# A change to a kernel

A Trainium2 kernel in Tile. Each change is traced through the code before it is run; then its result is given, and at the end why.

## The inputs

From the reference program:

~~~python
D_MODEL = 1024
BATCH = 1
SEQ = 512
DEPTH = 2
CHUNK = 64
N_A = max(1, DEPTH // 2)
N_B = DEPTH - N_A
GDN_HEADS = 8
GDN_HEAD_DIM = 128
GDN_WIDTH = GDN_HEADS * GDN_HEAD_DIM
CONV_WIDTH = 4
SB_HEADS = 16
SB_HEAD_DIM = 64
SB_WIDTH = SB_HEADS * SB_HEAD_DIM
Q_BLOCK = 128
EPS = 1e-6
DEPTH_2 = 1
ATT_HEADS = 16
ATT_KV_HEADS = 2
ATT_HEAD_DIM = 64
WINDOW = 128
ROPE_DIM = ATT_HEAD_DIM // 4
ROPE_THETA = 500000.0
ML_HEADS = 8
ML_QK_DIM = 64
ML_V_DIM = 128
ML_CHUNK = 64
GATE_CAP = 15.0
PEER_HEADS = 8
PEER_KEY_DIM = 128
N_KEYS = 128
N_EXPERTS = N_KEYS * N_KEYS
PEER_TOPK = 16
PEER_TOKEN_BLOCK = 128
ATT_Q_W = ATT_HEADS * ATT_HEAD_DIM
ATT_KV_W = ATT_KV_HEADS * ATT_HEAD_DIM
ML_QK_W = ML_HEADS * ML_QK_DIM
ML_V_W = ML_HEADS * ML_V_DIM
IN_SPLITS = (ATT_Q_W, ATT_KV_W, ATT_KV_W, ML_QK_W, ML_QK_W, ML_V_W, ML_HEADS, ML_HEADS, ML_V_W, D_MODEL, D_MODEL)
IN_WIDTH = ATT_Q_W + 2 * ATT_KV_W + 2 * ML_QK_W + 2 * ML_V_W + 2 * ML_HEADS + 2 * D_MODEL
def setup_inputs(seed=0):
    out = dict(first_inputs(seed))
    for name, value in second_inputs(seed + 1).items():
        if name != "x":
            out[name + "_2"] = value
    return out
def setup_inputs(seed=0):
    import zlib
    import numpy as np
    out = dict(_drawn_inputs(seed))
    spreads = {}
    factors = {'norm_g': 3.134,
     'o_gain_a': 4.105,
     'kv_norm_g': 5.047,
     'b_ada_kv': 3.674,
     'k_gain': 8.0,
     'q_gain_b': 8.0,
     'ml_i_bias_2': 64.0,
     'q_norm_gain_2': 37.782,
     'k_norm_gain_2': 33.661,
     'attn_sinks_2': 64.0,
     'ml_out_norm_gain_2': 30.4,
     'norm1_gain_2': 2.878,
     'norm2_gain_2': 8.0}
    for name, (base, spread) in spreads.items():
        noise = np.random.default_rng([zlib.crc32(name.encode()), seed]).standard_normal(out[name].shape)
        drawn = base * np.exp(spread * noise) if base else spread * noise
        out[name] = __import__('jax').numpy.asarray(drawn.astype(out[name].dtype))
    for name, factor in factors.items():
        out[name] = (out[name] * factor).astype(out[name].dtype)
    return out
~~~

## The kernel

This version passes the check below. Parts that the changes do not touch are left out, as marked.

~~~python
import math
from contextlib import ExitStack, contextmanager
import numpy as np
import concourse.bass as bass
import concourse.tile as tile
from concourse import mybir
from concourse._compat import with_exitstack
F32 = mybir.dt.float32
F32R = mybir.dt.float32r
I32 = mybir.dt.int32
U32 = mybir.dt.uint32
BF16 = mybir.dt.bfloat16
AF = mybir.ActivationFunctionType
ALU = mybir.AluOpType
AX = mybir.AxisListType
P = 128
T = 512
D = 1024
KC = D // P
NT = T // P
EPS = 1e-6
NEG = -float(2.0 ** 100)
# ... lines 23 to 28 stand in the diff
        self._dump = dump
        self.const = ctx.enter_context(tc.tile_pool(name="const", bufs=1))
        self.xp = ctx.enter_context(tc.tile_pool(name="xp", bufs=1))
        self.psst = ExitStack()
        self.ps = self.psst.enter_context(tc.tile_pool(name="ps", bufs=2, space=bass.MemoryType.PSUM))
# ... lines 34 to 41 left out
    def ring(self, blocks, raw, split, part=KC):
# ... lines 43 to 47 left out
    def pj(self):
# ... lines 49 to 53 left out
        return self.ps.tile([P, 512], F32, tag="pj", name=f"pj{self.uid}")
    def psum(self, stack, **bufs):
        self.uid += 1
        self.pp = stack.enter_context(self.tc.tile_pool(name=f"pp{self.uid}", bufs=1, space=bass.MemoryType.PSUM))
        self.pbufs = bufs
        self.tag = next(iter(bufs))
    def pg(self, tag=None):
        self.uid += 1
        tag = tag or self.tag
        return self.pp.tile([P, 512], F32, tag=tag, name=f"{tag}{self.uid}", bufs=self.pbufs[tag])
# ... lines 64 to 75 left out
    def split(self, h, l, src, ea=None, eb=None):
        nc = self.nc
        if ea is None:
            nc.scalar.activation(h, src, AF.Copy)
        else:
            ea.tensor_copy(h, src)
        return (eb or nc.vector).tensor_tensor(l, src, h.bitcast(F32), op=ALU.subtract)
    def mm3(self, out, lh, ll, rh, rl, start, stop):
        mm = self.nc.tensor.matmul
        mm(out, lh, rh, start=start, stop=False)
        mm(out, lh, rl, start=False, stop=False)
        mm(out, ll, rh, start=False, stop=stop)
# ... lines 88 to 91 left out
    def rsqrt(self, pool, src, shape, scale, name, bufs=None):
        nc = self.nc
        n = math.prod(shape)
        v = pool.tile([P, n], F32, tag=f"rv{n}", name=f"rv_{name}", **({} if bufs is None else {"bufs": bufs}))
# ... lines 96 to 98 left out
    def rows_of(self, cols, psum=None):
# ... lines 100 to 109 left out
        self.ident, self.ones, sel = self.load_const(const, ("id", "one", "sel"))
        self.selr = const.tile([P, 16], F32R, name="selr")
        nc.vector.tensor_copy(self.selr, sel[:, :16])
    def col(self, name, i=0, n=None):
        o, w = COLS[name]
        if n is None:
            return self.cols[:, o:o + w]
        return self.cols[:, o + i:o + i + n]
# ... lines 118 to 128 left out
    def ada(self, pool, w, j, bias, out, off=False):
        nc = self.nc
        self.uid += 1
        raw = pool.tile([P, D], F32, tag="ada", name=f"ada{self.uid}")
# ... lines 133 to 140 left out
    def rstd(self, pool, xT, name, psum=None):
# ... lines 142 to 165 left out
        n = pool.tile([P, T], F32, tag=tag, name=f"n_{name}{k}", **({} if bufs is None else {"bufs": bufs}))
# ... lines 167 to 173 left out
    def in_order(self):
        tc, bb = self.tc, self.nc.cur_bb.bb
        n = len(bb.instructions)
        yield
        last = None
        for i in list(bb.instructions)[n:]:
            if i.engine == mybir.EngineType.PE:
                if last is not None:
                    tc.add_manual_dep(i, last.name, mybir.DependencyInfo(
                        mybir.DependencyClass.NoSync, mybir.DependencyReason.DATA), reason="in_order")
                last = i
    def wtile(self, w, j0, n=2, ks=slice(0, KC)):
# ... lines 186 to 189 left out
            raw = self.wr.tile([P, KC, P], F32, tag="raw", name=f"wr{self.uid}_{j}")
# ... lines 191 to 193 left out
        def at(k):
            f = k // self.part
            if f not in parts:
                fs = slice(max(f * self.part, ks.start), min((f + 1) * self.part, ks.stop))
                wh = self.ws.tile([P, self.blocks, self.part, P], F32R, tag="wh", name=f"wh{self.uid}")
                wl = self.ws.tile([P, self.blocks, self.part, P], F32R, tag="wl", name=f"wl{self.uid}")
                o = slice(fs.start - f * self.part, fs.stop - f * self.part)
                for j, raw in enumerate(raws):
                    self.split(wh[:, j, o], wl[:, j, o], raw[:, fs], eb=nc.gpsimd if self.uid % 9 else nc.vector)
                parts[f] = wh, wl
            wh, wl = parts[f]
# ... lines 205 to 210 stand in the diff
            at = self.wtile(w, j0 + g, n, ks)
            if self.part == KC:
                for k in range(ks.start, ks.stop):
                    at(k)
            for j in range(n):
                p = self.pj()
# ... lines 217 to 224 stand in the diff
            at = self.wtile(w, j0 + g, n)
            for i2 in range(0, NT, 2):
                p = self.pj()[:, :2 * n * P].rearrange("p (i c) -> p i c", i=2)
                for i in range(2):
# ... lines 229 to 235 stand in the diff
        for i in range(NT):
            for k in range(KC):
                self.mm3(p[:, i * 16:(i + 1) * 16], H[:, k, i * P:(i + 1) * P], L[:, k, i * P:(i + 1) * P],
                         w16[0][:, k], w16[1][:, k], k == 0, k == KC - 1)
        cb(p[:, :NT * 16].rearrange("p (i c) -> p i c", i=NT))
    def residual(self, w, act, gate, x_in, x_out, scratch=None, parts=(slice(0, KC),)):
        nc = self.nc
        held = {}
        def cb(j, p, first, last):
            src = x_in(j) if first else held.pop(j)
            out = x_out[:, j] if last else src
            if gate is None:
                nc.vector.tensor_tensor(out, src, p, op=ALU.add)
            else:
                nc.vector.scalar_tensor_tensor(out, p, gate[:, j:j + 1], src, op0=ALU.mult, op1=ALU.add)
            held[j] = out
            if last:
                held["sq"] = self.square(out, src if scratch is None else scratch(j), held.get("sq"), nc.vector)
        for ks in parts:
# ... lines 255 to 264 left out
_layout_cols([("norm_g", 16), ("b_ada", 48), ("kv_norm_g", 8), ("b_ada_kv", 16),
              ("conv_w", 96), ("o_gain", 1), ("k_gain", 1), ("q_gain", 1),
# ... lines 267 to 277 stand in the diff
    S1, S2, S3, R1 = (3, 4), (6, 2), (3, 4), 3
    def gdn(self):
# ... lines 280 to 284 left out
        with ExitStack() as st:
            self.ring(1, self.RAW, self.SB_, self.PART)
            self.psum(st, n=2, v0=1, v1=1, s0=1, s1=1)
            hp = st.enter_context(tc.tile_pool(name="g_h", bufs=1))
            rw = st.enter_context(tc.tile_pool(name="g_rows", bufs=1))
# ... lines 290 to 296 left out
            rt = rts.enter_context(tc.tile_pool(name="g_rt", bufs=1))
            with tc.tile_pool(name="g_t", bufs=2) as tmp, tc.tile_pool(name="g_ada0", bufs=self.A0) as ap0:
# ... lines 299 to 309 left out
                for k in range(KC):
# ... lines 311 to 321 left out
                    for cb, (p, raw) in first.items():
                        if k % 2 == 0:
                            parts[cb] = [tmp.tile([P, 2, P], F32R, tag=f"w0{s}", name=f"w0{s}{cb}_{k}", bufs=self.WB) for s in "hl"]
# ... lines 325 to 334 left out
            G, beta, beg, kd, t1, t2, rm = (rt.tile([8, T], F32, name=f"r_{n}") for n in ("G", "beta", "beg", "kd", "t1", "t2", "rm"))
# ... lines 336 to 359 left out
            gcol = rw.tile([P, 4, NT, 8], F32, name="gcol")
            nc.vector.tensor_copy(gcol, pc[:, :4 * NT * 8].rearrange("p (q i h) -> p q i h", q=4, i=NT))
            rr = rw.tile([P, T], F32R, name="rr")
# ... lines 363 to 447 left out
    def gdn_head(self, hd, h, q, k, v, z, gcol, rows, oT):
        nc = self.nc
        dcm, strm, lvs, lv0t = self.masks
        mm = nc.tensor.matmul
# ... lines 452 to 489 left out
        nc.gpsimd.tensor_tensor(B, A, strm.unsqueeze(1).to_broadcast([P, NT, P]), op=ALU.mult)
        for i2 in range(0, NT, 2):
# ... lines 492 to 508 left out
        nc.vector.tensor_tensor(vb, v4(p), rk.unsqueeze(2).to_broadcast([P, NT, P]), op=ALU.mult)
# ... lines 510 to 516 left out
        X, XT = new(f"X{v}", [NT, P], 2), new(f"XT{v}", [NT, P])
        nc.gpsimd.tensor_tensor(X, B, bc(lv0t), op=ALU.mult)
        nc.gpsimd.tensor_tensor(XT, Ls, bc(lvs[0]), op=ALU.mult)
        nc.vector.tensor_tensor(X, bc(self.ident), X, op=ALU.subtract)
        nc.vector.tensor_tensor(XT, bc(self.ident), XT, op=ALU.subtract)
        for lv in range(1, 6):
            Lm = new(f"Lm{v}", [NT, P])
            nc.gpsimd.tensor_tensor(Lm, Ls, bc(lvs[lv]), op=ALU.mult)
            if lv > 1:
# ... lines 526 to 528 left out
                XT = new(f"XT{v}", [NT, P])
# ... lines 530 to 540 left out
            X = X2
# ... lines 542 to 555 left out
        for c in range(T // 64):
            i, b = divmod(c, 2)
            pr, qr = slice(b * 64, b * 64 + 64), slice(64 - b * 64, 128 - b * 64)
# ... lines 559 to 577 left out
        for _ in range(2):
# ... lines 579 to 581 left out
        nc.gpsimd.tensor_tensor(o, o, r.unsqueeze(2).to_broadcast([P, NT, P]), op=ALU.mult)
# ... lines 583 to 586 left out
class Sb(Gdn):
    def headnorm(self, pool, name, gain, out, after=None, swap=None):
        nc = self.nc
        xs = {}
        def cb(g, n, i2, p):
            w = 2 * n
            x = pool.tile([P, T], F32, tag="nsq", name=f"nsq_{name}{g}_{i2}", bufs=3)[:, :w * 128]
            x = x.rearrange("p (i a b) -> p i a b", i=2, b=64)
            pv = p.rearrange("p i (a b) -> p i a b", b=64)
            nc.scalar.activation(x, pv, AF.Square)
            ss = pool.tile([P, 2, w], F32, tag=f"nss{w}", name=f"nss_{name}{g}_{i2}")
            nc.vector.tensor_reduce(ss, x, axis=AX.X, op=ALU.add)
            r = self.rsqrt(pool, ss.rearrange("p i a -> p (i a)"), [2 * w], 1.0 / 64, f"{name}{g}_{i2}")
            r = r.rearrange("p (i a) -> p i a", i=2).unsqueeze(3).to_broadcast([P, 2, w, 64])
            nc.vector.tensor_tensor(x, pv, r, op=ALU.mult)
# ... lines 602 to 609 stand in the diff
                    for t2 in range(0, NT, 2):
                        src = xs[t2][:, :, 2 * j:2 * j + 2]
                        if which:
                            sw = pool.tile([P, 2, 2, 64], F32, tag="nsw", name=f"nsw_{name}{g}_{t2}")
                            for e in range(2):
                                nc.gpsimd.tensor_copy(sw[:, :, e], src[:, :, 1 - e])
                            src = sw
                        for i in range(2):
                            t0 = (t2 + i) * P
                            nc.tensor.transpose(pT[:, t0:t0 + P], src[:, i].rearrange("p a b -> p (a b)"), self.ident)
                    nc.scalar.activation(swap if which else out(g + j), pT, AF.Copy, scale=gain)
        return cb
    def sb(self, x1):
        nc, tc, a = self.nc, self.tc, self.a
        with ExitStack() as st:
# ... lines 625 to 628 left out
            kv = st.enter_context(tc.tile_pool(name="s_kv", bufs=1))
            wk = st.enter_context(tc.tile_pool(name="s_wk", bufs=2))
            big = lambda tag, name: hp.tile([P, KC, T], F32R, tag=tag, name=name)
            kH, kL, hH, hL = big("kH", "kH"), big("kL", "kL"), big("hH1", "hH1"), big("hL1", "hL1")
            idr, sbm, nui = self.load_const(kv, ("id", "sbm", "nui"), F32R)
# ... lines 634 to 637 left out
            sk, sc = kv.tile([P, KC], F32, name="sck"), kv.tile([P, KC], F32, name="sc1")
            nc.vector.scalar_tensor_tensor(sk, self.modk[:, 8:16], 1.0, self.col("kv_norm_g"), op0=ALU.add, op1=ALU.mult)
            nc.vector.scalar_tensor_tensor(sc, self.mod1[:, 8:16], 1.0, self.col("norm_g", 8, 8), op0=ALU.add, op1=ALU.mult)
            qg = kv.tile([P, 1], F32, name="qg8")
            nc.vector.tensor_scalar(qg, self.col("q_gain"), 0.125, None, op0=ALU.mult)
            self.spare = self.SPARE_SB.split()
            self.modnorm(wk, x1, r, sk, self.modk[:, :8], kH, kL, "lk", "q1", 4)
            self.modnorm(wk, x1, r, sc, self.mod1[:, :8], hH, hL, "l1", "q1", 4)
            kT = kv.tile([P, KC, T], F32, name="kT")
# ... lines 647 to 653 stand in the diff
                t = z[j] = wk.tile([P, T], F32, tag="z1", name=f"z1_{j}", bufs=3)
                nc.vector.tensor_scalar(t, p, -80.0, None, op0=ALU.max)
                nc.scalar.activation(t, t, AF.Exp, scale=-1.0)
                nc.scalar.activation(t, t, AF.Ln, bias=1.0)
                nc.scalar.activation(t, t, AF.Exp, scale=-1.0)
                nc.vector.tensor_tensor(t, t, p, op=ALU.mult)
            q = {}
            def query(j):
                q[j] = wk.tile([P, T], F32, tag="q1", name=f"q1_{j}", bufs=4)
                return q[j]
            for j2 in range(0, 8, 2):
                self.proj_tok(a["w_in_b"], j2, 2, (hH, hL), self.headnorm(wk, f"q{j2}", qg, lambda j: query(j2 + j)))
                self.proj_T(a["w_in_b"], 8 + j2, 2, (hH, hL), lambda j, p: silu_z(j2 + j, p))
                for j in (j2, j2 + 1):
                    po = self.sb_pair(wk, j, kT[:, j], q[j], v, idr, sbm, nui, nones)
# ... lines 669 to 674 left out
    def sb_pair(self, wk, j, kT, qT, v, idr, sbm, nui, nones):
        nc = self.nc
        mm = nc.tensor.matmul
# ... lines 678 to 700 left out
        for n in names:
            e = int(n[1])
            for b in {"a": (0,), "b": (1, 3), "c": (2,)}[n[0]]:
                for b2 in range(b, NT):
                    m = nui if b2 == b else nones
                    R = reg(bank, e, b)[:, (b2 - b) * P:]
                    for s in (sH, sL):
                        mm(R, m, reg(s, e, b2), start=False, stop=True, skip_group_check=True)
            wt[n] = wk.tile([P, bank[n].shape[1]], F32, tag="spc" if n[0] == "c" else "sp", name=f"wt{n}_{j}",
                            bufs=2 if n[0] == "c" else self.SP)
            nc.scalar.activation(wt[n], bank[n], AF.Exp)
        po = self.pg()
        with self.in_order():
            for b in range(NT):
                for e in range(2):
                    h = 2 * j + e
                    mm(po[half[e], b * P:], v[:, b, h * 64:(h + 1) * 64], reg(wt, e, b), start=b == 0, stop=b == NT - 1)
        return po
# ... lines 719 to 725 stand in the diff
        pi = pool.tile([P, NT], I32, name="pos_i")
        nc.sync.dma_start(pi, self.a["pos"])
# ... lines 728 to 730 left out
        nc.vector.tensor_tensor(ang, pf.unsqueeze(2).to_broadcast([P, NT, 8]),
                                self.col("invf").unsqueeze(1).to_broadcast([P, NT, 8]), op=ALU.mult)
# ... lines 733 to 749 left out
    def rope(self, pool, cos, sin, gain, w):
        nc = self.nc
        def after(x, i2):
            g = gain.unsqueeze(1).unsqueeze(1).to_broadcast([P, 2, w, 64])
            nc.gpsimd.tensor_tensor(x, x, g, op=ALU.mult)
            c = cos[:, i2:i2 + 2].unsqueeze(2).to_broadcast([P, 2, w, 8])
            s = sin[:, i2:i2 + 2].unsqueeze(2).to_broadcast([P, 2, w, 8])
            t = pool.tile([P, 4, 2, w, 8], F32, tag=f"rope{w}", name="rope_t")
            x1, x2 = x[:, :, :, 0:8], x[:, :, :, 8:16]
            for k, (u, v) in enumerate(((x1, c), (x2, s), (x2, c), (x1, s))):
                nc.vector.tensor_tensor(t[:, k], u, v, op=ALU.mult)
# ... lines 761 to 824 stand in the diff
        nc.sync.dma_start(w16[0], a["w16_in"])
        self.split(w16[1], w16[2], w16[0])
        p = self.pg()
# ... lines 828 to 830 left out
        rt = rw
        rest = [rows[:8, k] for k in range(KC)]
        row = lambda n, w=T: rest.pop() if w == T else rt.tile([8, w], F32, name=f"m_{n}")
        bias = rt.tile([8, 2], F32, name="m_bias")
# ... lines 835 to 837 left out
        nc.scalar.activation(av, pi, AF.Tanh, bias=bias[:, 0:1], scale=1.0 / 15)
        nc.scalar.activation(f, pf, AF.Tanh, bias=bias[:, 1:2], scale=1.0 / 15)
        nc.vector.tensor_scalar(f, f, 15.0, None, op0=ALU.mult)
        nc.scalar.activation(t, f, AF.Abs)
        nc.scalar.activation(t, t, AF.Exp, scale=-1.0)
        nc.scalar.activation(t, t, AF.Ln, bias=1.0)
# ... lines 844 to 869 left out
        nc.scalar.activation(b, b, AF.Exp, scale=-2.0)
# ... lines 871 to 876 left out
        gcol = rw.tile([P, 3, NT, 8], F32, name="mcol")
        nc.vector.tensor_copy(gcol, pc[:, :3 * NT * 8].rearrange("p (q i h) -> p q i h", q=3, i=NT))
        rr = rw.tile([P, T], F32R, name="mrr")
# ... lines 880 to 882 left out
        selp = rw.tile([P, 4, 2, 64], F32R, name="selp")
# ... lines 884 to 886 left out
    def mlstm_pair(self, wk, j, qT, kT, mv, gcol, rr, selp, dcm, mo, hH, hL):
        nc = self.nc
        mm = nc.tensor.matmul
# ... lines 890 to 894 left out
        for e in range(2):
            pr = slice(e * 64, e * 64 + 64)
# ... lines 897 to 906 left out
        PT, W = {}, {}
# ... lines 908 to 916 left out
        with self.in_order():
            for i in range(NT):
                for e in range(2):
                    pr = slice(e * 64, e * 64 + 64)
# ... lines 921 to 925 left out
        at = lambda i, e: num[(2 * i + e) // 3][:, (2 * i + e) % 3]
# ... lines 927 to 946 left out
        d2, ss = new("md2", [NT, 2]), new("mss", [NT, 2])
        o = new("mo_t", [2 * NT, P], 1)
        for g in range(0, 2 * NT, 3):
            n = min(3, 2 * NT - g)
            nc.scalar.activation(d2.rearrange("p i e -> p (i e)")[:, g:g + n], num[g // 3][:, :n, P], AF.Square)
            for k in range(g, g + n):
                nc.scalar.activation(o[:, k], num[g // 3][:, k - g, :P], AF.Square,
                                     accum_out=ss.rearrange("p i e -> p (i e)")[:, k:k + 1])
        nc.vector.tensor_tensor(d2, d2, gcol[:, 2, :, 2 * j:2 * j + 2], op=ALU.max)
        nc.vector.tensor_scalar(d2, d2, EPS, None, op0=ALU.mult)
        nc.vector.scalar_tensor_tensor(d2, ss, 1.0 / 128, d2, op0=ALU.mult, op1=ALU.add)
        d2 = d2.rearrange("p i e -> p (i e)")
# ... lines 959 to 970 left out
    def second(self, x):
        nc, tc, a = self.nc, self.tc, self.a
        w = a["w_in"]
        with ExitStack() as st:
# ... lines 975 to 979 left out
            mix = big("mix", "mix", F32)
            aH, aL = big("aH", "aH"), big("aL", "aL")
            dcm, = self.load_const(ct, ("dcm",))
            rw = st.enter_context(tc.tile_pool(name="m_rw", bufs=1))
            self.ring(2, 2, *self.S2)
            qk = st.enter_context(tc.tile_pool(name="m_qk", bufs=2))
            t = {}
            def mqk(j2):
# ... lines 988 to 995 stand in the diff
                wk = s1.enter_context(tc.tile_pool(name="c_wk", bufs=2))
                c1 = s1.enter_context(tc.tile_pool(name="c_c1", bufs=1))
                idr, wp, wc = self.load_const(c1, ("id", "wp", "wc"), F32R)
                wmask = c1.tile([P, 2, 2 * P], F32R, name="wmask")
                nc.vector.memset(wmask[:, 0, :P].bitcast(F32), NEG)
                nc.vector.tensor_copy(wmask[:, 1, :P], wp.bitcast(F32))
                for i in range(2):
                    nc.vector.tensor_copy(wmask[:, i, P:], wc.bitcast(F32))
                wmask = [wmask[:, i] for i in range(2)]
                cos, sin = self.rope_tables(c1)
                r = self.rstd(wk, x, "l2")
                self.spare = self.SPARE_2.split()
                self.modnorm(wk, x, r, self.col("norm1"), None, hH, hL, "l2", "qT", 4)
                kT, kTs = c1.tile([P, T], F32, name="kT2"), c1.tile([P, T], F32, name="kTs2")
# ... lines 1010 to 1041 stand in the diff
                self.mlgh = rw.tile([P, 8], F32, name="mlgh")
                nc.vector.tensor_scalar(self.mlgh, self.col("ml_gain"), 0.5, None, op0=ALU.mult)
                wk = s2.enter_context(tc.tile_pool(name="m_wk", bufs=2))
                gp = s2.enter_context(tc.tile_pool(name="c_g", bufs=8))
                self.proj_T(a["w_branch_attn"], 0, 8, (aH, aL),
                            lambda j, p: nc.vector.tensor_tensor(mix[:, j], mix[:, j], p, op=ALU.mult))
                mH, mL = big("aH", "mH"), big("aL", "mL")
# ... lines 1049 to 1053 left out
                g, todo = {}, list(range(KC))
                def space(j):
                    g[j] = gp.tile([P, T], F32, tag="gate", name=f"gate{j}")
# ... lines 1057 to 1071 stand in the diff
                    nc.gpsimd.tensor_tensor(mix[:, j], mix[:, j], g[j], op=ALU.add)
                self.proj_T(a["w_branch_mlstm"], 0, 8, (mH, mL), branch)
            self.dump("mix", mix)
            xH, xL = big("hH2", "xH"), big("hL2", "xL")
            for k in range(KC):
                self.split(xH[:, k], xL[:, k], mix[:, k])
            self.residual(a["w_out"], (xH, xL), None, lambda j: x[:, j], x, lambda j: mix[:, j])
            self.dump("x3", x)
        return x
class Peer(Second):
    NH, K = 8, 16
# ... lines 1083 to 1088 left out
    def peer(self, x, out, dense, sparse):
        nc, tc, a = self.nc, self.tc, self.a
        NH, K = self.NH, self.K
        ND = len(dense)
        N = ND * P
        i0, = sparse
        with ExitStack() as st:
            self.ring(2, 3, *self.S3)
            c = st.enter_context(tc.tile_pool(name="p_c", bufs=1))
            dram = st.enter_context(tc.tile_pool(name="p_dram", bufs=1, space=bass.MemoryType.DRAM))
# ... lines 1099 to 1113 stand in the diff
            with tc.tile_pool(name="p_t", bufs=2) as tmp:
                r = self.rstd(tmp, x, "l3")
                self.spare = self.SPARE_P.split()
                for k in range(KC):
                    n = tmp.tile([P, T], F32, tag="n", name=f"n_l3{k}")
                    nc.vector.scalar_tensor_tensor(n, x[:, k], self.col("norm2", k, 1), r, op0=ALU.mult, op1=ALU.mult)
                    self.split(nH[:, k], nL[:, k], n, eb=nc.gpsimd if k % 2 else nc.vector)
                    nc.tensor.transpose(xn[:, k * P:(k + 1) * P], n[:, i0 * P:(i0 + 1) * P], self.ident)
                self.proj_T(a["peer_w_query"], 0, 8, (nH, nL), lambda j, p: nc.scalar.copy(qT[:, j], p))
# ... lines 1123 to 1127 left out
            wk = s1.enter_context(tc.tile_pool(name="p_wk", bufs=1))
            wait = dram.tile([P, P, N], F32, name="wait")
            self.filled, self.share, self.due, self.dve = 0, 0.0, 0.0, 0.0
            self.gs, self.came = [], []
            def fill(share):
# ... lines 1133 to 1145 left out
            self.fill = fill
            gate, d1, d2 = self.peer_pick(wk, i0, qT, keys, small)
            g0 = c.tile([P, NH * K], F32, name="gate0")
            nc.gpsimd.tensor_copy(g0, gate)
            idx = c.tile([P, NH * K], I32, name="idx0")
            nc.vector.scalar_tensor_tensor(d1, d1, float(P), d2, op0=ALU.mult, op1=ALU.add)
            nc.vector.tensor_copy(idx, d1)
            n = NH * K
            self.gs = [(name, s) for name in ("down", "up") for s in range(n)]
            self.idx, self.gate0, self.xn, self.act0 = idx, g0, xn, c.tile([P, n], F32, name="act0")
# ... lines 1156 to 1162 stand in the diff
                self.gathered(*self.came.pop(0))
            s1.close()
            sx.close()
            self.psst.close()
            self.combine(st, x, dense, i0, G, out, wait)
# ... lines 1168 to 1175 left out
    def peer_pick(self, wk, i, qT, keys, small):
        nc = self.nc
        NH, K = self.NH, self.K
        new = lambda tag, shape, dt=F32, bufs=1: wk.tile([P] + shape, dt, tag=tag, name=f"{tag}_{i}", bufs=bufs)
        ts, ti = new("ts", [NH, 2, K], bufs=2), new("ti", [NH, 2, K], U32)
        for h4 in range(0, NH, 4):
            for p in range(2):
                pr = slice(p * 64, p * 64 + 64)
# ... lines 1184 to 1201 left out
        gate = new("gate", [NH, K], bufs=2)
        nc.vector.tensor_tensor(gate, best, best[:, :, 0:1].to_broadcast([P, NH, K]), op=ALU.subtract)
        nc.scalar.activation(gate, gate, AF.Exp)
        sm = new("gsum", [NH])
        nc.vector.tensor_reduce(sm, gate, axis=AX.X, op=ALU.add)
        nc.vector.reciprocal(sm, sm)
        nc.vector.tensor_tensor(gate, gate, sm.unsqueeze(2).to_broadcast([P, NH, K]), op=ALU.mult)
# ... lines 1209 to 1224 left out
        for half in range(2):
            hot = new("hot", [NH, K, K], BF16)
            nc.vector.tensor_tensor(hot.rearrange("p h k c -> p (h k) c"),
                                    place[:, half].rearrange("p h k -> p (h k)").unsqueeze(2).to_broadcast([P, NH * K, K]),
                                    small.unsqueeze(1).to_broadcast([P, NH * K, K]), op=ALU.is_equal)
            nc.vector.tensor_tensor(hot, hot, tif[:, :, half].unsqueeze(2).to_broadcast([P, NH, K, K]), op=ALU.mult)
            o = new(f"part{half}", [NH, K], bufs=2)
            n = K // 2
            while n > 1:
                nc.vector.tensor_tensor(hot[:, :, :, :n], hot[:, :, :, :n], hot[:, :, :, n:2 * n], op=ALU.add)
                n //= 2
# ... lines 1236 to 1242 stand in the diff
        p = self.pg("s")
        for z, s in enumerate((d1, d2, gate)):
# ... lines 1245 to 1262 stand in the diff
                for t4 in range(0, 8, 4):
                    pm = self.pg("m")
                    for t in range(4):
                        nc.tensor.matmul(pm[:, t * P:(t + 1) * P], one[:, t4 + t], two[:, t4 + t], start=True, stop=True)
                    nc.scalar.copy(stage[:, :, t8 + t4:t8 + t4 + 4], pm.rearrange("p (t j) -> p j t", t=4))
            nc.sync.dma_start(Gd[tg], stage)
        return Gd
    def gather(self, n, pool=None, vector=None):
        nc, tc = self.nc, self.tc
        behind = lambda ins: ExitStack() if ins is None else tc.issue_after(ins.ins)
        for _ in range(n):
# ... lines 1274 to 1289 left out
    def table(self, name, j, eb, raw=None):
        h = self.tab.tile([P, KC * P], F32R, tag="th", name=f"{name}h{j}")
        l = self.tab.tile([P, KC * P], F32R, tag="tl", name=f"{name}l{j}")
        raw = (self.raw if raw is None else raw).tile([P, KC * P], F32, tag="raw", name=f"{name}r{j}")
        self.nc.sync.dma_start(raw, self.a[f"peer_{name}_j"][j])
        return h, l, self.split(h, l, raw, eb=eb)
    def activations(self, j, N, eb):
        wh, wl, ins = self.table("down", j, eb)
        pa = self.pj()[:, :N]
        for k in range(KC):
            ks = slice(k * P, (k + 1) * P)
# ... lines 1301 to 1304 left out
    def combine(self, st, x, dense, i0, G, out, wait):
        nc, tc = self.nc, self.tc
        mm = nc.tensor.matmul
        JG, TG, ND = self.JG, self.TG, len(dense)
        N = ND * P
        wk = st.enter_context(tc.tile_pool(name="p_k", bufs=2))
        more = st.enter_context(tc.tile_pool(name="p_raw2", bufs=3, reuse_waits="tile"))
        banks = lambda name, bufs: st.enter_context(
            tc.tile_pool(name=name, bufs=bufs, space=bass.MemoryType.PSUM, reuse_waits="tile"))
        first, gathered, others = banks("p_a", 2), banks("p_s", 1), banks("p_b", 2 * ND - 2)
        po = [[(others if z else first).tile([P, T], F32, tag="acc", name=f"acc{z}_{b}") for b in range(2)] for z in range(ND)]
# ... lines 1316 to 1329 left out
                Gt = wk.tile([P, ND, P // TG, JG, TG], F32, tag="G", name=f"Gt{j}", bufs=3)
# ... lines 1331 to 1351 left out
            o = self.raw.tile([P, D], F32, tag="raw", name=f"o{i}")
# ... lines 1353 to 1366 left out
    same = (p // 64) == (f // 64)
# ... lines 1368 to 1392 left out
    def col(v):
        v = np.asarray(v, f32).reshape(-1, 128)
        return v.T
# ... lines 1396 to 1407 left out
    return np.ascontiguousarray(np.concatenate(parts, axis=1))
# ... lines 1409 to 1452 left out
~~~

## The check

Each version is built for the chip and then run in the instruction-level simulator with its race detector on. The run must end, and the outputs must be finite and agree with the reference within bounds. A version can fail by a data race, a semaphore race, a deadlock, NaN or inf, wrong values, a read of memory that it has not written, or a refusal by the build. The simulator fills memory that was never written with NaN and refuses most reads of bytes that still belong to an earlier tile. Tile gives a tile its slot at its first write; tiles of one tag take their slots in the order in which the code first writes them, while other ready work may be reordered; a deadlock over slots is found when the kernel is built.

## Change 1, to the kernel above

~~~diff
--- before.py
+++ after.py
@@ -23,6 +23,16 @@
 CONST = {n: i for i, n in enumerate((
     "id", "one", "bd", "nui", "sbm", "dcm", "str", "lv0", "lv1", "lv2", "lv3", "lv4", "lv5", "lv0t",
     "wp", "wc", "sel"))}
+def run(steps, n=10 ** 6):
+    for _ in range(n):
+        if next(steps, run) is run:
+            break
+def weave(main, fill, n):
+    owed = 0.0
+    for _ in main:
+        owed += n
+        run(fill, int(owed))
+        owed -= int(owed)
 class Net:
     def __init__(self, ctx, tc, a, dump=None):
         self.ctx, self.tc, self.nc, self.a = ctx, tc, tc.nc, a
@@ -205,6 +215,8 @@
             return wh[:, :n, k % self.part], wl[:, :n, k % self.part]
         return at
     def proj_T(self, w, j0, nblk, act, cb, ks=slice(0, KC)):
+        run(self.proj_steps(w, j0, nblk, act, cb, ks))
+    def proj_steps(self, w, j0, nblk, act, cb, ks=slice(0, KC)):
         H, L = act
         for g in range(0, nblk, self.blocks):
             n = min(self.blocks, nblk - g)
@@ -217,8 +229,14 @@
                 for k in range(ks.start, ks.stop):
                     wh, wl = at(k)
                     self.mm3(p, wh[:, j], wl[:, j], H[:, k], L[:, k], k == ks.start, k == ks.stop - 1)
-                cb(g + j, p)
+                    if k == ks.stop - 1:
+                        cb(g + j, p)
+                    yield
     def proj_tok(self, w, j0, nblk, act, cb):
+        for later in self.proj_tok_steps(w, j0, nblk, act, cb):
+            if later:
+                later()
+    def proj_tok_steps(self, w, j0, nblk, act, cb):
         H, L = act
         for g in range(0, nblk, 2):
             n = min(2, nblk - g)
@@ -229,7 +247,9 @@
                     tt = slice((i2 + i) * P, (i2 + i + 1) * P)
                     for k in range(KC):
                         self.mm3(p[:, i].rearrange("p (j c) -> p j c", j=n), H[:, k, tt], L[:, k, tt], *at(k), k == 0, k == KC - 1)
-                cb(g, n, i2, p)
+                        if k % 2 and not (i and k == KC - 1):
+                            yield
+                yield cb(g, n, i2, p)
     def proj_small(self, w16, act, cb):
         H, L = act
         p = self.pg()
@@ -267,11 +287,10 @@
               ("norm1", 8), ("qn", 64), ("kn", 64), ("ml_gain", 8), ("norm2", 8),
               ("alog", 1), ("dtb", 1), ("mib", 1), ("mfb", 1), ("sink", 16), ("invf", 8)])
 class Gdn(Net):
-    SPARE_SB, SPARE_2, SPARE_P = "pj pj l l", "pj pj l l", "pj pj s s"
+    SPARE_SB, SPARE_2, SPARE_P = "pj pj l l", "pj pj l l", "pj pj s m"
     RAW, SB_, PART = 3, 3, 2
     FIRST, OFF, A0, WB, SPARE_0, SQ = (0, 8, 16), (), 12, 6, "v0", 8
     SP = 5
-    PTB = 4
     YB = 8
     EARLY_A, EARLY_OUT = (slice(0, 7), slice(7, 8)), (slice(0, 6), slice(6, 8))
     RATE, LV = 1.0, 100
@@ -602,8 +621,8 @@
             if after is not None:
                 after(x, i2)
             xs[i2] = x
-            if i2 < NT - 2:
-                return
+            return (lambda: turn(g, n)) if i2 == NT - 2 else None
+        def turn(g, n):
             for j in range(n):
                 for which in (0, 1)[:1 if swap is None else 2]:
                     pT = self.pg(self.TT)
@@ -647,7 +666,7 @@
             v = kv.tile([P, NT, D], F32, name="v")
             self.proj_tok(a["w_kv"], 0, 8, (kH, kL), self.headnorm(wk, "k", self.col("k_gain"), lambda j: kT[:, j]))
             self.proj_tok(a["w_kv"], 8, 8, (kH, kL),
-                          lambda g, n, i, p: nc.scalar.copy(v[:, i:i + 2, g * P:(g + n) * P], p))
+                          lambda g, n, i, p: nc.scalar.copy(v[:, i:i + 2, g * P:(g + n) * P], p) and None)
             oH, oL = big("kH", "oH1"), big("kL", "oL1")
             z = {}
             def silu_z(j, p):
@@ -719,7 +738,8 @@
 TWO_PI_1, TWO_PI_2, TWO_PI_3 = 6.28125, 0.0019350051879882812, 3.019916050561733e-07
 ROUND = 1.5 * 2.0 ** 23
 class Second(Sb):
-    GA, GM = (0, 0, 0, 8), (0, 0, 0, 8)
+    TURN, GA, BESIDE = 6, 13, 2.3
+    GM = 0, 0, 0, 8
     def rope_tables(self, pool):
         nc = self.nc
         n = NT * 8
@@ -761,64 +781,85 @@
             nc.vector.tensor_tensor(x1, t[:, 0], t[:, 1], op=ALU.subtract)
             nc.vector.tensor_tensor(x2, t[:, 2], t[:, 3], op=ALU.add)
         return after
-    def window_pair(self, wk, j, qT, kTx, v, wmask, idr, aH, aL):
+    def window_logits(self, wk, j, t2, qT, kTx, wmask, idr):
         nc = self.nc
         mm = nc.tensor.matmul
         kv = j // 4
-        po = self.pg("l")
         sink = self.col("sink", 2 * j, 2).unsqueeze(1).to_broadcast([P, 2, 2])
-        for t2 in range(0, NT, 2):
-            small = lambda n: wk.tile([P, 2, 2], F32, tag=n, name=f"{n}{j}_{t2}", bufs=3)
-            mx, den, sm = small("mx"), small("den"), small("sm")
-            lg = [self.pg("l").rearrange("p (i s) -> p i s", i=2) for e in range(2)]
-            with self.in_order():
+        small = lambda n: wk.tile([P, 2, 2], F32, tag=n, name=f"{n}{j}_{t2}", bufs=3)
+        mx, den, sm = small("mx"), small("den"), small("sm")
+        lg = [self.pg("l").rearrange("p (i s) -> p i s", i=2) for e in range(2)]
+        for e in range(2):
+            for i in range(2):
+                mm(lg[e][:, i], idr, wmask[t2 + i > 0], start=i == 0, stop=False, skip_group_check=True)
+        for i in range(2):
+            tb = t2 + i
+            n = P if tb == 0 else 2 * P
+            for e in range(2):
+                pr = slice(e * 64, e * 64 + 64)
+                mm(lg[e][:, i, 2 * P - n:], qT[pr, tb * P:(tb + 1) * P], kTx[e == kv][pr, (tb + 1) * P - n:(tb + 1) * P],
+                   start=False, stop=i == 1, skip_group_check=True)
+        for e in range(2):
+            nc.vector.tensor_reduce(mx[:, :, e], lg[e], axis=AX.X, op=ALU.max)
+        nc.vector.tensor_tensor(mx, mx, sink, op=ALU.max)
+        nc.vector.tensor_tensor(den, sink, mx, op=ALU.subtract)
+        nc.vector.tensor_scalar(mx, mx, -1.0, None, op0=ALU.mult)
+        nc.scalar.activation(den, den, AF.Exp)
+        Pm = [wk.tile([P, 2, 2 * P], F32, tag="Pm", name=f"Pm{j}_{t2}_{e}", bufs=4) for e in range(2)]
+        for e in range(2):
+            for i in range(2):
+                nc.scalar.activation(Pm[e][:, i], lg[e][:, i], AF.Exp, bias=mx[:, i, e:e + 1], accum_out=sm[:, i, e:e + 1])
+        nc.vector.tensor_tensor(den, den, sm, op=ALU.add)
+        nc.vector.reciprocal(den, den)
+        for e in range(2):
+            for i in range(2):
+                n = min(t2 + i + 1, 2)
+                x = Pm[e][:, i, (2 - n) * P:]
+                nc.vector.tensor_scalar(x, x, den[:, i, e:e + 1], None, op0=ALU.mult)
+        return Pm
+    def window_turn(self, wk, j, t2, e, Pm):
+        nc = self.nc
+        pT = self.pg("l")
+        k = 0
+        for i in range(2):
+            for b in range(2 - min(t2 + i + 1, 2), 2):
+                nc.tensor.transpose(pT[:, k * P:(k + 1) * P], Pm[e][:, i, b * P:(b + 1) * P], self.ident)
+                k += 1
+        PT = wk.tile([P, 4, P], F32, tag="PT", name=f"PT{j}_{e}_{t2}", bufs=4)
+        (nc.scalar.copy if e else nc.vector.tensor_copy)(PT[:, :k], pT[:, :k * P].rearrange("p (k t) -> p k t", t=P))
+        return PT
+    def window_values(self, j, t2, po, PT, v):
+        mm = self.nc.tensor.matmul
+        kv = j // 4
+        k = 0
+        for tb in (t2, t2 + 1):
+            n = min(tb + 1, 2)
+            for b in range(n):
                 for e in range(2):
-                    for i in range(2):
-                        mm(lg[e][:, i], idr, wmask[t2 + i > 0], start=i == 0, stop=False, skip_group_check=True)
-                for i in range(2):
-                    tb = t2 + i
-                    n = P if tb == 0 else 2 * P
-                    for e in range(2):
-                        pr = slice(e * 64, e * 64 + 64)
-                        mm(lg[e][:, i, 2 * P - n:], qT[pr, tb * P:(tb + 1) * P], kTx[e == kv][pr, (tb + 1) * P - n:(tb + 1) * P],
-                           start=False, stop=i == 1, skip_group_check=True)
-            for e in range(2):
-                nc.vector.tensor_reduce(mx[:, :, e], lg[e], axis=AX.X, op=ALU.max)
-            nc.vector.tensor_tensor(mx, mx, sink, op=ALU.max)
-            nc.vector.tensor_tensor(den, sink, mx, op=ALU.subtract)
-            nc.vector.tensor_scalar(mx, mx, -1.0, None, op0=ALU.mult)
-            nc.scalar.activation(den, den, AF.Exp)
-            Pm = [wk.tile([P, 2, 2 * P], F32, tag="Pm", name=f"Pm{j}_{t2}_{e}", bufs=4) for e in range(2)]
-            for e in range(2):
-                for i in range(2):
-                    nc.scalar.activation(Pm[e][:, i], lg[e][:, i], AF.Exp, bias=mx[:, i, e:e + 1], accum_out=sm[:, i, e:e + 1])
-            nc.vector.tensor_tensor(den, den, sm, op=ALU.add)
-            nc.vector.reciprocal(den, den)
+                    mm(po[e * 64:e * 64 + 64, tb * P:(tb + 1) * P], v[:, tb + 1 - n + b, kv * 64:kv * 64 + 64], PT[e][:, k],
+                       start=b == 0, stop=b == n - 1)
+                k += 1
+    def window_steps(self, wk, q, kTx, v, wmask, idr, aH, aL):
+        units = [(j, t2) for j in range(8) for t2 in range(0, NT, 2)]
+        Pm, po = {}, None
+        for n in range(-1, len(units)):
+            if n + 1 < len(units):
+                j, t2 = units[n + 1]
+                Pm[n + 1] = self.window_logits(wk, j, t2, q[j], kTx, wmask, idr)
+                yield
+            if n < 0:
+                continue
+            j, t2 = units[n]
             PT = []
             for e in range(2):
-                pT = self.pg("l")
-                k = 0
-                for i in range(2):
-                    n = min(t2 + i + 1, 2)
-                    x = Pm[e][:, i, (2 - n) * P:]
-                    nc.vector.tensor_scalar(x, x, den[:, i, e:e + 1], None, op0=ALU.mult)
-                    for b in range(n):
-                        nc.tensor.transpose(pT[:, k * P:(k + 1) * P], x[:, b * P:(b + 1) * P], self.ident)
-                        k += 1
-                PT.append(wk.tile([P, 4, P], F32, tag="PT", name=f"PT{j}_{e}_{t2}", bufs=self.PTB))
-                ev = nc.scalar.copy if e else nc.vector.tensor_copy
-                ev(PT[e][:, :k], pT[:, :k * P].rearrange("p (k t) -> p k t", t=P))
-            k = 0
-            with self.in_order():
-                for i in range(2):
-                    tb = t2 + i
-                    n = min(tb + 1, 2)
-                    for b in range(n):
-                        for e in range(2):
-                            mm(po[e * 64:e * 64 + 64, tb * P:(tb + 1) * P], v[:, tb + 1 - n + b, kv * 64:kv * 64 + 64], PT[e][:, k],
-                               start=b == 0, stop=b == n - 1)
-                        k += 1
-        self.split(aH[:, j], aL[:, j], po)
+                PT.append(self.window_turn(wk, j, t2, e, Pm[n]))
+                yield
+            if t2 == 0:
+                po = self.pg("l")
+            self.window_values(j, t2, po, PT, v)
+            if t2:
+                self.split(aH[:, j], aL[:, j], po)
+            yield
     def gate_rows(self, rows, rw, tmp, act):
         nc, a = self.nc, self.a
         w16 = [tmp.tile([P, KC, 40], dt, tag=f"w16{n}", name=f"w16b{n}", bufs=1) for n, dt in (("", F32), ("h", F32R), ("l", F32R))]
@@ -988,8 +1029,8 @@
                 def keep(name, j, p, scale):
                     t[name, j] = qk.tile([P, T], F32, tag=name, name=f"{name}{j}")
                     nc.scalar.activation(t[name, j], p, AF.Copy, scale=scale)
-                self.proj_T(w, 10 + j2, 2, act, lambda j, p: keep("mq", j2 + j, p, 1.0))
-                self.proj_T(w, 14 + j2, 2, act, lambda j, p: keep("mk", j2 + j, p, 0.125))
+                yield from self.proj_steps(w, 10 + j2, 2, act, lambda j, p: keep("mq", j2 + j, p, 1.0))
+                yield from self.proj_steps(w, 14 + j2, 2, act, lambda j, p: keep("mk", j2 + j, p, 0.125))
             with ExitStack() as s1:
                 self.TT = "l"
                 self.psum(s1, l=6)
@@ -1010,32 +1051,45 @@
                 v = c1.tile([P, NT, P], F32, name="v2")
                 knorm = self.headnorm(wk, "ak", 1.0, lambda j: kT, self.rope(wk, cos, sin, self.col("kn"), 2), kTs)
                 def kvcb(g, n, i2, p):
-                    knorm(0, 1, i2, p[:, :, :P])
                     nc.vector.tensor_copy(v[:, i2:i2 + 2], p[:, :, P:])
+                    return knorm(0, 1, i2, p[:, :, :P])
                 self.proj_tok(w, 8, 2, act, kvcb)
                 q = {}
                 def query(j):
                     q[j] = wk.tile([P, T], F32, tag="qT", name=f"qT{j}", bufs=4)
                     return q[j]
-                def gates(c0, out, todo, n):
+                def gates(c0, out, n0=0, n=KC):
                     def gate(j, p):
                         g = out(j)
                         nc.scalar.activation(g, p, AF.Tanh, scale=0.5)
                         nc.vector.tensor_scalar(g, g, 0.5, 0.5, op0=ALU.mult, op1=ALU.add)
-                    if n:
-                        j0 = todo[0]
-                        self.proj_T(w, c0 + j0, n, act, lambda j, p: gate(j0 + j, p))
-                        del todo[:n]
-                todo = list(range(KC))
-                for j2 in range(0, 8, 2):
-                    self.proj_tok(w, j2, 2, act, self.headnorm(wk, f"aq{j2}", 0.125, lambda j: query(j2 + j),
-                                                               self.rope(wk, cos, sin, self.col("qn"), 4)))
-                    for j in (j2, j2 + 1):
-                        self.window_pair(wk, j, q[j], {True: kT, False: kTs}, v, wmask, idr, aH, aL)
-                    if j2 == 2:
-                        gcol, rr, selp = self.gate_rows(mix, rw, c1, act)
-                    gates(34, lambda j: mix[:, j], todo, self.GA[j2 // 2])
-                mqk(0)
+                    return self.proj_steps(w, c0 + n0, n, act, lambda j, p: gate(n0 + j, p))
+                def queries(j2):
+                    return self.proj_tok_steps(w, j2, 2, act, self.headnorm(wk, f"aq{j2}", 0.125, lambda j: query(j2 + j),
+                                                                            self.rope(wk, cos, sin, self.col("qn"), 4)))
+                def beside():
+                    g = gates(34, lambda j: mix[:, j])
+                    for j2 in (2, 4, 6):
+                        for turn in queries(j2):
+                            yield
+                        for _ in range(self.TURN):
+                            next(g)
+                            yield
+                        turn()
+                        yield
+                        for _ in range(self.GA):
+                            next(g)
+                            yield
+                    yield from g
+                    yield from mqk(0)
+                gcol, rr, selp = self.gate_rows(mix, rw, c1, act)
+                for turn in queries(0):
+                    if turn:
+                        turn()
+                with self.in_order():
+                    fill = beside()
+                    weave(self.window_steps(wk, q, {True: kT, False: kTs}, v, wmask, idr, aH, aL), fill, self.BESIDE)
+                    run(fill)
             self.dump("aH", aH.bitcast(F32))
             with ExitStack() as s2:
                 self.psum(s2, w=2, num=3, pc=1)
@@ -1057,15 +1111,15 @@
                     return g[j]
                 for j2 in range(0, 4, 2):
                     if j2:
-                        mqk(j2)
+                        run(mqk(j2))
                     for j in (j2, j2 + 1):
                         self.proj_T(w, 26 + 2 * j, 2, act, lambda e, p: ogate(2 * j + e, p))
                         mv = wk.tile([P, NT, 2, P + 1], F32, tag="mv", name=f"mv{j}")
                         nc.gpsimd.memset(mv[:, :, :, P:], 1.0)
                         self.proj_tok(w, 18 + 2 * j, 2, act, lambda g, n, i2, p: nc.scalar.copy(
-                            mv[:, i2:i2 + 2, :, :P], p.rearrange("p i (h c) -> p i h c", c=P)))
+                            mv[:, i2:i2 + 2, :, :P], p.rearrange("p i (h c) -> p i h c", c=P)) and None)
                         self.mlstm_pair(wk, j, t["mq", j], t["mk", j], mv, gcol, rr, selp, dcm, lambda h: o[h], mH, mL)
-                        gates(42, space, todo, self.GM[j])
+                        run(gates(42, space, 0, self.GM[j]))
                 self.dump("mH", mH.bitcast(F32))
                 def branch(j, p):
                     nc.vector.tensor_tensor(g[j], g[j], p, op=ALU.mult)
@@ -1099,15 +1153,15 @@
             sx = ExitStack()
             xn = sx.enter_context(tc.tile_pool(name="p_xn", bufs=1, space=bass.MemoryType.PSUM)).tile([P, D], F32, name="xn")
             s1 = ExitStack()
-            self.psum(s1, s=2, m=2)
+            self.psum(s1, s=1, m=2, k=1)
             keys = c.tile([P, NH, P], F32, name="keys")
             nc.sync.dma_start(keys, a["sub_keysT"])
             iota = c.tile([P, P], F32, name="iota")
             nc.gpsimd.iota(iota, [[1, P]], base=0, channel_multiplier=0, allow_small_or_imprecise_dtypes=True)
             small = c.tile([P, self.K], BF16, name="small")
             nc.gpsimd.tensor_copy(small, iota[:, :self.K])
-            iota8 = c.tile([P, P, 8], BF16, name="iota8")
-            nc.gpsimd.tensor_copy(iota8, iota.unsqueeze(2).to_broadcast([P, P, 8]))
+            count = self.pg("k")[:, :P]
+            nc.vector.tensor_copy(count, iota)
             nH, nL = c.tile([P, KC, T], F32R, name="nH"), c.tile([P, KC, T], F32R, name="nL")
             self.gp = st.enter_context(tc.tile_pool(name="p_g", bufs=self.LAG + 2))
             qT = s1.enter_context(tc.tile_pool(name="p_q", bufs=1)).tile([P, NH, T], F32, name="pqT")
@@ -1156,7 +1210,7 @@
             G = []
             for i in dense:
                 gate, d1, d2 = self.peer_pick(wk, i, qT, keys, small)
-                G.append(self.gate_matrix(wk, dram, i, gate, d1, d2, iota, iota8))
+                G.append(self.gate_matrix(wk, dram, i, gate, d1, d2, count))
             fill(1.0)
             self.gather(sum(g[0] == "down" for g in self.gs))
             while self.came:
@@ -1236,7 +1290,7 @@
             nc.vector.tensor_tensor(o, hot[:, :, :, 0], hot[:, :, :, 1], op=ALU.add)
             part.append(o.rearrange("p h k -> p (h k)"))
         return gate.rearrange("p h k -> p (h k)"), part[0], part[1]
-    def gate_matrix(self, wk, dram, i, gate, d1, d2, iota, iota8):
+    def gate_matrix(self, wk, dram, i, gate, d1, d2, count):
         nc = self.nc
         TG = self.TG
         Gd = dram.tile([P // TG, P, P, TG], F32, name=f"G{i}")
@@ -1245,18 +1299,17 @@
             nc.tensor.transpose(p[:, z * P:(z + 1) * P], s, self.ident)
         sl = wk.tile([P, 3, P], F32, tag="slots", name=f"slots{i}", bufs=2)
         nc.scalar.copy(sl, p[:, :3 * P].rearrange("p (z t) -> p z t", z=3))
-        slb = wk.tile([P, P], BF16, tag="slotsb", name=f"slotsb{i}", bufs=2)
-        nc.scalar.copy(slb, p[:, P:2 * P])
         for tg in range(P // TG):
             stage = wk.tile([P, P, TG], F32, tag="stage", name=f"stage{i}_{tg}", bufs=2)
             for t8 in range(0, TG, 8):
                 self.fill(self.BUILD / 16)
                 tt = slice(tg * TG + t8, tg * TG + t8 + 8)
                 one = wk.tile([P, 8, P], F32, tag="one", name=f"one{i}_{tg}_{t8}", bufs=2)
-                nc.vector.tensor_tensor(one, iota.unsqueeze(1).to_broadcast([P, 8, P]),
+                nc.vector.tensor_tensor(one, count.unsqueeze(1).to_broadcast([P, 8, P]),
                                         sl[:, 0, tt].unsqueeze(2).to_broadcast([P, 8, P]), op=ALU.is_equal)
                 hot = wk.tile([P, P, 8], BF16, tag="hot2", name=f"hot{i}_{tg}_{t8}", bufs=2)
-                nc.vector.tensor_tensor(hot, iota8, slb[:, tt].unsqueeze(1).to_broadcast([P, P, 8]), op=ALU.is_equal)
+                nc.vector.tensor_tensor(hot, count.unsqueeze(2).to_broadcast([P, P, 8]),
+                                        sl[:, 1, tt].unsqueeze(1).to_broadcast([P, P, 8]), op=ALU.is_equal)
                 two = wk.tile([P, 8, P], F32, tag="two", name=f"two{i}_{tg}_{t8}", bufs=2)
                 nc.gpsimd.tensor_tensor(two, hot.rearrange("p j t -> p t j"),
                                         sl[:, 2, tt].unsqueeze(2).to_broadcast([P, 8, P]), op=ALU.mult)
~~~

### Trace

1. The hunks, in order.
- `run` and `weave` added: plain Python that steps generators.
- `proj_T` and `proj_tok` become wrappers over `proj_steps` (a yield per k) and `proj_tok_steps` (a yield per two k, plus the value of `cb`).
- `SPARE_P` becomes "pj pj s m", and `PTB` goes.
- `headnorm` returns a closure `turn` instead of transposing at once; the `v` callbacks gain `and None`.
- `GA` becomes 13; `TURN = 6` and `BESIDE = 2.3` are new.
- `window_pair` is cut into logits, turn, values and `window_steps`; PSUM tag "l", SBUF tags "Pm", "PT", "mx".
- `mqk` becomes a generator; `gates` returns one; `gate_rows` moves ahead; the attention phase is woven under one `in_order`.
- The Peer PSUM pool becomes s=1, m=2, k=1; `count` in PSUM replaces `iota8`, and `slb` goes.

2. `run` and the wrappers. `next(steps, run) is run` ends on exhaustion, and 10**6 exceeds any generator here. `proj_tok` calls each non-None `later()` at once, before the next group overwrites `xs`. `cb` returns a closure only at `i2 == NT - 2` = 2. The copy callbacks return None or a falsy value. Order for these callers is kept, except that `kvcb` now copies into `v` before it calls `knorm`.

3. Peer PSUM. Banks: "pj" 2, `xn` 1024 fp32 = 4 KiB = 2, s 1, m 2, k 1, making 8 of 8. `count` is written by `nc.vector.tensor_copy(count, iota)` in fp32 and read only by VectorE. Each `is_equal` has one PSUM input, `count`, and one SBUF input, `sl`; the Trainium skill's PSUM page allows at most one PSUM tensor input per VectorE instruction. The GpSimd multiply reads `hot` and `sl`, both SBUF. Tag "k" has one tile, so nothing displaces it. Whether the unseen lines of `peer_pick` hold two "s" tiles at once cannot be settled from the printed lines.

4. `gate_rows(mix, ...)` takes scratch rows from `mix`. It is now traced before `beside` writes `mix[:, j]`; `gcol`, `rr` and `selp` are tiles of `rw`. That order is data-safe.

5. Does `q[j]` exist when `window_logits` asks for it? Main yields: 1 for n=-1, then 4 per unit (3 for the last). Logits of unit u come before yield 2+4(u-1). A `queries` call yields 4+3+1 = 8 per `i2`, so 16. One cycle of `beside` is 16+6+1+13 = 36 steps, with `turn()` at fill steps 23, 59 and 95. Unit 4 (j=2) follows 13 yields, about 29 fill steps, past 23. Unit 8 follows 29 yields, 66 steps, past 59. Unit 12 follows 45 yields, 103 steps, past 95. Every `q[j]` is there.

6. Slots of "qT" (bufs=4). q4 and q5 are written at step 59, at about yield 26, when logits of unit 7 are already traced; q0 and q1 (units 0 to 3) are done on PE. q6 and q7 at step 95, about yield 42, follow unit 11, past q2 and q3. No wait points forwards.

7. Tag "l" (6 bufs). `po` lives across two units while two `lg`, two `pT` and the `turn` tiles pass. Those are emptied by VectorE or ScalarE with no later PE work needed, so they free in order. "nsq" (3) holds two `x` until `turn`, and the next query's second `x` comes after that turn. Both close.

8. Tags "wh"/"wl". `self.ring(2, 2, *self.S2)` with S2 = (6, 2) passes `split=6, part=2`. `at` makes a tile per part and caches it in `parts[f]`, so there are KC/2 = 4 parts per group. The pool line is left out; the argument named `split` with value 6 is the printed count of those slots. In `proj_steps` each part is read for j=0 and again for j=1, so a started group keeps its parts until its ninth step or later. In `proj_tok_steps` all four parts are read for i=0, i=1 and both `i2`, so a query needs four alive together. Now `g` is suspended while a query runs: do the two fit in six?

9. Count gate steps; a group is 2×8 = 16.
- Query 2: `g` unstarted, 0 + 4 parts.
- Before query 4: 6+13 = 19 = 16+3. Group 2 has done k=0,1,2, so f=0 and f=1 are held: 2 + 4 = 6. It just fits.
- Before query 6: 38 = 32+6. Group 3 has done k=0..5, so f=0,1,2 are held for j=1: 3 + 4 = 7, against six slots.

10. Follow query 6. Its f=0,1,2 take the three slots left. Its f=3 is first written by the split for k=6, i=0, and needs a seventh. Which slot can free? The gate's three parts wait for the matmuls of group 3's j=1, steps 41 to 46, all traced after query 6. The query's own three parts are read again for i=1 and `i2`=2, after the k=6 matmul.

11. Could the scheduler run the gate matmuls first? The whole weave stands under `with self.in_order():`, which chains each PE instruction to the previous traced one with `add_manual_dep`. So the k=6 matmul of query 6 must precede every reader that would free a slot, while it needs the tile that waits for that slot. First writes within the tag also keep code order. The cycle is closed: split of f=3, slot, later matmul, PE order, matmul of k=6, split of f=3.

12. Raw tiles point the same way: splits are emitted lazily, so a suspended gate group still needs its two `raw` tiles for the unmade parts. At query 4 that means four alive; the bufs of `wr` are left out, so this could only bring the stall earlier. `run(fill)` and `mqk(0)` add no further holders.

13. Weighing. The PSUM `count`, the early `gate_rows` and the `q` rotation all hold. The weight-slot cycle at query 6 is fixed by 6+13 not being a multiple of 16 and by the forced PE order, so it stands on every schedule and is met when slots are assigned. The forecast is a deadlock over slots, found at the build.

Verdict before the run: it deadlocks (chance of passing: 5 in 100).

### Result

The version deadlocked.

~~~text
DeadlockException: Deadlock detected!
Tile wr563_0_9596 (needed by I-9597, InstDMACopy from kernel.py::201) is waiting for a slot of tag 'raw' of pool 'wr518' (bufs=2); all of that tag's slots are held by wr560_0_9553, wr560_1_9555.
If the tiles on a line above must be live at the same time, raise bufs= for their tag or give some of them another tag.
  line 1502, in kernel: with tile.TileContext(nc, schedule_with_timeline_sim=True) as tc:
~~~

## Trying a fix

Step 12 already found this fault. The suspended gate group still holds wr560_0 and wr560_1, both 'raw' slots that self.ring(2, 2, *self.S2) gives (bufs=2), when the next query, likely j2 = 4, needs wr563_0. Each cycle must take whole 16-step gate groups, so GA must be 10.

~~~diff
--- before.py
+++ after.py
@@ -739,5 +739,5 @@
 ROUND = 1.5 * 2.0 ** 23
 class Second(Sb):
-    TURN, GA, BESIDE = 6, 13, 2.3
+    TURN, GA, BESIDE = 6, 10, 2.3
     GM = 0, 0, 0, 8
     def rope_tables(self, pool):
~~~

With 6 + 10 = 16 steps, gates stop after 16, 32 and 48, so no raw, weight or PSUM tile of a half-done group meets a query. A cycle is now 33 fill steps, with turns at 23, 56 and 89; units 4, 8 and 12 follow about 29, 66 and 103, so every q exists. The qT slots free in time as well. The Peer PSUM tags, partly hidden, remain the chief risk. Chance of passing: 85 in 100.

The patched version passed the check.

The run confirms that whole gate groups before each query end the stall; it was in the simulator, not on a chip, and the Peer hunks were not tested alone. "Each cycle must take whole 16-step gate groups, so GA must be 10" is stricter than the rule. A query needs both raw slots free and, by step 8's reading, at most two "wh" parts held. By count, `GA` 8 or 9 gives that too: 14 or 15 gate steps before query 4, and 28 or 30 before query 6, leave the open group's raws fully split and at most two parts still to be read. Neither was run. The query's number is a guess. The patch cures the fault. The three gate steps fewer per cycle are not lost: `yield from g` issues them after the third cycle, still within `weave` by the count of its steps. More raw and weight slots in `ring` might serve, space permitting.

## Why change 1 failed

The deciding rule comes from the check's stated Tile rules: tiles of one tag are first written in code order, and each needs a free slot. A group's raws stay held until its last part is split, and the open group's owed "wh" and "wl" writes come after the query's, which wait for the query's own raws. Before the change `proj_T` and `proj_tok` finished each weight group before another asked for slots. The six steps before `turn()` still leave a group open, but `turn()` takes no weights.

On a chip. The build stops while the instructions are being ordered, so no program exists and nothing reaches a chip.

The trace in hindsight. The forecast of a slot deadlock was right. The cycle it followed, "wh" slots at query 6, was not the one reported; the "raw" tag stopped the build, likely at query 4. Steps 8 and 9 supplied the deciding count, a suspended gate group beside a query with 19 = 16 + 3, and step 12 named the tag.

Step 9: "It just fits" is true of "wh" and "wl"; the raws do not fit at query 4.

Step 12: "the bufs of `wr` are left out" overlooks that the argument `raw` of `self.ring(2, 2, *self.S2)` prints 2, by the same reading step 8 used for `split`.

Step 13 put the stall on "The weight-slot cycle at query 6"; the reported stall is on "raw". Its "fixed by 6+13 not being a multiple of 16" is also too wide: a remainder is harmful only where the open group still holds raws or too many parts, as at 3 and 6 steps into a group.

Whether the seven "wh" parts of step 9 would also deadlock is not run; the patched version has no open group there. Its pass clears steps 3 and 4 in the simulator; steps 5 to 7 it bears out only at its own counts, a cycle of 33 steps with `turn()` at fill steps 23, 56 and 89.

To carry over. When a generator that loads weights lazily is suspended for another user of the same ring, count at each switch the slots of every tag the open group still holds, staging tiles as well as split parts, and check whether the switch falls on a group's end.
